# A change to a kernel

A Trainium2 kernel in raw Bass. Each change is traced through the code before it is run; then its result is given, and at the end why.

## The inputs

From the reference program:

~~~python
D_MODEL = 2048
BATCH = 1
SEQ = 256
DEPTH = 1
GRID_W = 64
MIX_WIDTH = D_MODEL
NA_WIDTH = D_MODEL // 4
NA_HEAD_DIM = 64
NA_HEADS = NA_WIDTH // NA_HEAD_DIM
NA_WIN_ROWS = 8
NA_WIN_COLS = 16
RW_WIDTH = 3 * D_MODEL // 8
RW_HEAD_DIM = 64
RW_HEADS = RW_WIDTH // RW_HEAD_DIM
DECAY_LORA = 64
ICLR_LORA = 64
GATE_LORA = 128
RET_WIDTH = MIX_WIDTH - NA_WIDTH - RW_WIDTH
RET_HEAD_DIM = 128
RET_HEADS = RET_WIDTH // RET_HEAD_DIM
RET_CHUNK = 128
NA_IN_COLS = 3 * NA_WIDTH
RW_IN_COLS = 3 * RW_WIDTH + 2 * DECAY_LORA + 2 * ICLR_LORA + GATE_LORA
RET_IN_COLS = 4 * RET_WIDTH
IN_COLS = NA_IN_COLS + RW_IN_COLS + RET_IN_COLS
D_FF = 4 * D_MODEL
NORM_EPS = 1e-6
LNX_EPS = 64e-5
kernel_name = 'hybrid_natten_rwkv7_retention_encoder'
_drawn_inputs = setup_inputs
def setup_inputs(seed: int = 0) -> dict:
    key = jax.random.key(seed)
    ks = jax.random.split(key, 24)
    f32 = jnp.float32
    def nrm(k, shape, scale):
        return jax.random.normal(k, shape, f32) * scale
    def gain(k, shape, base=1.0):
        return base + 0.05 * jax.random.normal(k, shape, f32)
    return {
        'x': nrm(ks[0], (BATCH, SEQ, D_MODEL), 1.0),
        'pre_mix_g': gain(ks[1], (DEPTH, D_MODEL)),
        'w_in': nrm(ks[2], (DEPTH, D_MODEL, IN_COLS), D_MODEL ** -0.5),
        'na_rpb': nrm(ks[3], (DEPTH, NA_HEADS, 2 * NA_WIN_ROWS - 1, 2 * NA_WIN_COLS - 1), 0.5),
        'rw_mu_prev': jax.random.uniform(ks[4], (DEPTH, RW_IN_COLS), f32, 0.0, 0.5),
        'rw_mu_next': jax.random.uniform(ks[5], (DEPTH, RW_IN_COLS), f32, 0.0, 0.5),
        'rw_w0': jax.random.uniform(ks[6], (DEPTH, 2, RW_WIDTH), f32, -4.0, 1.0),
        'rw_w2': nrm(ks[7], (DEPTH, 2, DECAY_LORA, RW_WIDTH), 0.5 * DECAY_LORA ** -0.5),
        'rw_a0': nrm(ks[8], (DEPTH, 2, RW_WIDTH), 0.5),
        'rw_a2': nrm(ks[9], (DEPTH, 2, ICLR_LORA, RW_WIDTH), 0.5 * ICLR_LORA ** -0.5),
        'rw_k_k': gain(ks[10], (DEPTH, RW_WIDTH), 0.85),
        'rw_k_a': gain(ks[11], (DEPTH, RW_WIDTH), 1.0),
        'rw_r_k': nrm(ks[12], (DEPTH, RW_HEADS, RW_HEAD_DIM), 0.1),
        'rw_g2': nrm(ks[13], (DEPTH, GATE_LORA, RW_WIDTH), GATE_LORA ** -0.5),
        'rw_lnx_g': gain(ks[14], (DEPTH, RW_WIDTH)),
        'rw_lnx_b': nrm(ks[15], (DEPTH, RW_WIDTH), 0.02),
        'w_out': nrm(ks[16], (DEPTH, MIX_WIDTH, D_MODEL), MIX_WIDTH ** -0.5),
        'post_mix_g': gain(ks[17], (DEPTH, D_MODEL)),
        'pre_mlp_g': gain(ks[18], (DEPTH, D_MODEL)),
        'w_up': nrm(ks[19], (DEPTH, D_MODEL, D_FF), D_MODEL ** -0.5),
        'w_down': nrm(ks[20], (DEPTH, D_FF, D_MODEL), D_FF ** -0.5),
        'post_mlp_g': gain(ks[21], (DEPTH, D_MODEL)),
    }
def setup_inputs(seed=0):
    import zlib
    import numpy as np
    out = dict(_drawn_inputs(seed))
    spreads = {}
    factors = {'rw_w2': 2.84, 'rw_k_k': 4.04, 'rw_lnx_b': 5.356}
    for name, (base, spread) in spreads.items():
        noise = np.random.default_rng([zlib.crc32(name.encode()), seed]).standard_normal(out[name].shape)
        drawn = base * np.exp(spread * noise) if base else spread * noise
        out[name] = __import__('jax').numpy.asarray(drawn.astype(out[name].dtype))
    for name, factor in factors.items():
        out[name] = (out[name] * factor).astype(out[name].dtype)
    return out
~~~

## The kernel

This version passes the check below. Parts that the changes do not touch are left out, as marked.

~~~python
from contextlib import ExitStack
import math
import numpy as np
import concourse.bass as bass
from concourse import mybir
ALU = mybir.AluOpType
ACT = mybir.ActivationFunctionType
F32 = mybir.dt.float32
F32R = mybir.dt.float32r
AX_X = mybir.AxisListType.X
P = 128
T = 256
TT = T // P
D = 2048
KT = D // P
NA_W, RW_W, RET_W = D // 4, 3 * D // 8, 3 * D // 8
NA_HEADS, NA_HD = NA_W // 64, 64
GRID_W, ROWS, WIN = 64, T // 64, 16
NA_T, RW_CT, RET_CT = 3 * NA_W // P, RW_W // P, RET_W // P
# ... lines 20 to 25 left out
C = 64
# ... lines 27 to 31 left out
HALF_KT = KT // 2
RAW = 4
# ... lines 34 to 37 left out
UP_H = OUT_H + 2 * KT
# ... lines 39 to 46 left out
GROUP_OF = {ct: n // 2 for n, ct in enumerate(RW_ORDER)}
# ... lines 48 to 57 left out
PLACE_OF = {tile: j for j, tile in enumerate(NR_ORDER)}
# ... lines 59 to 68 left out
    return tile if tile < NA_T else RW_T + tile
def token_half(g):
    j = 2 * (g - RW_GROUPS)
# ... lines 72 to 78 stand in the diff
MIX_GAPS = 1 + NA_T // 3 * ATTEND_GAPS + (RET_CT - NA_T // 3) * RETAIN_GAPS
MIX_DEPTHS = 19 * KT // 2
def depths_before():
    def spread(first, depths, gaps):
        return [first + depths * n // gaps for n in range(gaps)]
    tail = DEPTHS - MIX_DEPTHS - LAST_DEPTHS - TAIL_DEPTHS
    dense = DENSE_STEP * DENSE_GAPS
    done = spread(0, dense, DENSE_GAPS)
    done += spread(dense, tail - dense, RW_CT * TURN_GAPS)
    done += spread(tail, TAIL_DEPTHS, TAIL_GAPS)
    done += spread(tail + TAIL_DEPTHS, LAST_DEPTHS, 1)
    done += spread(DEPTHS - MIX_DEPTHS, MIX_DEPTHS, MIX_GAPS - 1)
# ... lines 91 to 102 left out
BLOCK_KT, BLOCK_T = 4, 4
# ... lines 104 to 119 left out
for _n, _w in (("g1", KT), ("g2", KT), ("mup", RW_T), ("mun", RW_T), ("w0", 2 * RW_CT), ("a0", 2 * RW_CT),
# ... lines 121 to 132 left out
def constants():
    c = np.zeros((P, CST_N), np.float32)
    late = np.zeros((P, LATE_N), np.float32)
    def put(name, a):
        dst, (lo, hi) = (c, CST[name]) if name in CST else (late, LATE[name])
        dst[:, lo:hi] = a.reshape(P, -1)
# ... lines 139 to 149 left out
    for d in range(2):
        for n, mask in enumerate((strict[d], incl[d], strict[d])):
# ... lines 152 to 172 left out
def layer(nc, x, pre_mix_g, w_in, na_rpb, rw_mu_prev, rw_mu_next, rw_w0, rw_w2, rw_a0, rw_a2, rw_k_k, rw_k_a,
          rw_r_k, rw_g2, rw_lnx_g, rw_lnx_b, w_out, post_mix_g, pre_mlp_g, w_up, w_down, post_mlp_g,
          cst_d, late_d, decay_d, vectors_d, x_t_d, out):
    with ExitStack() as ctx:
# ... lines 177 to 193 left out
        with nc.sbuf_tensor("arena_later", [P, ARENA - LATER], F32) as arena_later:
            pass
        spare = sb("spare", [P, 2, 2 * HELD - 2, HALF], F32R)
# ... lines 197 to 204 stand in the diff
        gate_bank = [bank[2], bank[4], bank[5]]
        def const(name):
            return cst[:, CST[name][0]:CST[name][1]]
        def vect(name):
            return vec[:, VEC[name][0]:VEC[name][1]]
# ... lines 210 to 230 left out
        sig_w = cut(X1, 2, T)
        rate = cut(X1 + 512, 2, T)
        kkn = cut(X1 + 1024, T)
        kk_sq = cut(X1 + 1280, T)
        w2s = cut(X1 + 1536, RW_W)
        a2s = cut(X1 + 2304, RW_W)
        z_wd = cut(X1 + 3072, T)
        z_ad = cut(X1 + 3328, T)
# ... lines 239 to 262 left out
        for q, at in enumerate((Q0, Q1)):
# ... lines 264 to 287 left out
        bias = cut(Q0, NA_HEADS, TT, T)
# ... lines 289 to 306 left out
        evens, odds = slice(0, C), slice(C, P)
# ... lines 308 to 343 left out
        s = {n: sem(n) for n in (
# ... lines 345 to 348 left out
            "lora_done", "lora_free", "wd_ready", "quarter_done", "eighth_done", "kk_sqd", "kk_summed", "kk_root", "kk_factor", "kk_spread", "kk_ready",
            "cum_ready", "exp_ready", "kb_ready", "bonus_in", "kd_scaled", "kd_ready", "kd_summed", "v_copied", "tilde_ready", "again_ready", "bm_done",
            "bkt_done", "vb_done", "bm_ready", "bkt_ready", "v_taken", "bonus_out", "query_ready", "zd_ready", "zt_ready", "zt_first", "unit_set", "p0_low", "p0_high",
# ... lines 352 to 363 left out
        def link(eng, counter, name, ins):
            counter[0] += 1
            ins.then_inc(s[name], 1)
            eng.wait_ge(s[name], counter[0])
        def run(pieces):
            for piece in pieces:
                piece()
        def nothing():
            pass
        def stage_a(gap, feed, tilde, products, level, chunk, starts, closing=(), tail=()):
            def turn(t):
                p = t % 2
# ... lines 376 to 389 stand in the diff
                        behind[3] = [feed(t + 2)[0]]
                else:
                    behind[4] = closing[0:2]
# ... lines 393 to 401 stand in the diff
                if n in starts:
                    run(named[starts[n]])
            for t in range(RW_CT):
                turn(t)
            for n in range(NC):
# ... lines 407 to 410 left out
                run(closing[2 + 2 * n:4 + 2 * n])
                gap()
# ... lines 413 to 420 stand in the diff
        def gap_of_turn(t, n):
            return DENSE_GAPS + t * TURN_GAPS + KEY_GAPS + 2 * n
# ... lines 423 to 425 left out
        def drained(eng, tile):
            eng.wait_ge(s["bank_free"], RW_GROUPS + PLACE_OF[tile] // 2 + 1)
        def place_free(eng, j):
            if j + 1 >= ZPAD_TILE:
                eng.wait_ge(s["pad_free"], PADS + RW_GROUPS)
            if AR_TILE <= j + 1 < MAIN_T:
                eng.wait_ge(s["y_done"], 4 * (AR_SLOT.index(2) + 1))
            if MAIN_T <= j < MAIN_T + 4:
# ... lines 434 to 440 stand in the diff
                eng.wait_ge(s["kd_summed"], RW_CT)
        def wide_of(g):
# ... lines 443 to 459 left out
        def backwards(tile, at):
            tokens = tile[:, at:at + GRID_W]
            steps = [list(pair) for pair in tokens.ap]
            last, count = steps[-1]
            return bass.AP(tensor=tokens.tensor, offset=tokens.offset + last * (count - 1),
                           ap=steps[:-1] + [[-last, count]])
# ... lines 466 to 474 left out
        place = {h: i for i, h in enumerate(SEQUENCE)}
# ... lines 476 to 485 left out
        def slot_free(eng, h):
            if spare_slot(h) is not None:
                eng.wait_ge(s["y_lo"], KT)
                if h >= DOWN_H:
                    eng.wait_ge(s["gemm_half"], UP_H)
            elif UP_H <= h < UP_H + 2:
                eng.wait_ge(s["held_free"], h - UP_H + 1)
            elif h == UP_H + 2:
                eng.wait_ge(s["gemm_half"], UP_H - 2 * HELD)
            elif h >= SPLIT:
                eng.wait_ge(s["gemm_half"], h - SPLIT + 1)
# ... lines 497 to 520 left out
        def raw_landed(eng, h):
            eng.wait_ge(raw_in[place[h] % RAW], 16 * (place[h] // RAW + 1))
# ... lines 523 to 525 left out
        def _(sp):
# ... lines 527 to 546 left out
            def fetch(h):
# ... lines 548 to 550 left out
                dst = raw[:, place[h] % RAW, :]
                if len(src.shape) == 3:
                    dst = dst.rearrange("p (k c) -> p k c", k=src.shape[1])
                sp.dma_start(dst, src).then_inc(raw_in[place[h] % RAW], 16)
            def fetch_first(half):
                kts = slice(half * BLOCK_KT // 2, (half + 1) * BLOCK_KT // 2)
                sp.dma_start(x_in[:, kts], x_t_d[:, kts]).then_inc(x_block_in[0] if half else s["first_x_in"], 16)
                dst = raw[:, 0, :].rearrange("p (k c) -> p k c", k=BLOCK_KT)
                sp.dma_start(dst[:, kts], source(0)[:, kts]).then_inc(raw_in[0] if half else s["first_raw_in"], 16)
# ... lines 560 to 563 left out
            for q in range(1, KT // BLOCK_KT):
                block = slice(q * BLOCK_KT, (q + 1) * BLOCK_KT)
# ... lines 566 to 576 left out
            for i in range(ROWS):
                half = GRID_W * (i % 2)
                for r in range(ROWS):
                    src = bass.AP(tensor=na_rpb.tensor, offset=(r - i + 7) * 31 + WIN - 1 - (GRID_W - 1),
                                  ap=[[1, GRID_W], [15 * 31, NA_HEADS], [1, GRID_W]])
                    dst = bias[half:half + GRID_W, :, i // 2, r * GRID_W:(r + 1) * GRID_W]
                    sp.dma_start(dst, src).then_inc(s["bias_in"], 16)
# ... lines 584 to 600 left out
            for t in range(TT):
                for c, (lo, hi) in enumerate(PIECES[t]):
# ... lines 603 to 606 left out
        def _(pool):
            for _ in range(2):
                pool.sem_inc(s["relu_free"], 1)
            pool.wait_ge(s["h_lo"], KT)
# ... lines 611 to 617 stand in the diff
                    pool.wait_ge(s["tilde_ready"], 2 * t + d)
                    pool.tensor_tensor(bn, kkn, rate[:, d], ALU.mult).then_inc(s["kb_ready"], 1)
                def first():
# ... lines 621 to 630 left out
                def queries(d):
                    pool.wait_ge(s["kk_ready"], t + 1)
# ... lines 633 to 644 left out
                return [first, nothing, nothing, bonus_and_queries, lambda: key_rate(1), nothing, nothing, lambda: queries(1),
                        nothing]
# ... lines 647 to 656 left out
            def gap():
                done = DONE[at["gap"]]
                while at["scale"] < RW_GROUPS and complete(at["scale"]) + SCALE_LAG <= done:
                    scale_z(at["scale"])
                    at["scale"] += 1
                at["gap"] += 1
            def products(t, p, steps, early):
# ... lines 664 to 667 left out
                def first_inverse(d):
                    pool.wait_ge(s["bm_ready"], 4 * t + (2 * d + 2))
                    half = slice(d * NC, (d + 1) * NC)
                    if d == 0:
                        pool.wait_ge(s["query_ready"], 2 * t + 2)
                        for e in range(2):
                            h = slice(e * C, e * C + C)
# ... lines 675 to 682 left out
                def unit_columns(d):
                    pool.wait_ge(s["zt_first"], 2 * t + (d + 1))
                    half, kept = slice(d * NC, (d + 1) * NC), slice((1 - d) * C // 2, (2 - d) * C // 2)
# ... lines 686 to 688 left out
                steps[0]()
                gap()
                run(early[0])
# ... lines 692 to 742 left out
        def _(dve):
# ... lines 744 to 777 left out
            def coefficients():
                nxt(dve.tensor_scalar(small[:, 64:64 + RW_T], vect("mup"), -1.0, 1.0, ALU.mult, ALU.add))
                dve.tensor_tensor(small[:, 64:64 + RW_T], small[:, 64:64 + RW_T], vect("mun"), ALU.subtract).then_inc(
                    s["coef_ready"], 1)
                dve.tensor_scalar(small[:, 32:32 + RW_CT], vect("ka"), -1.0, 1.0, ALU.mult, ALU.add)
                dve.tensor_scalar(small[:, 48:48 + RW_CT], vect("kk"), -1.0, None, ALU.mult).then_inc(s["coef_ready"], 1)
# ... lines 784 to 812 left out
            def shift(g):
                tiles = group_tiles(g)
                dve.wait_ge(s["bank_free"], g + 1)
                for mu, at in (("mup", 0), ("mun", 2)):
                    for j, n in enumerate(tiles):
                        ct = RW_ORDER[n]
                        z = z_of(ct)
                        last = dve.scalar_tensor_tensor(z, zpad[:, g % PADS, j, at:at + T], vect(mu)[:, ct:ct + 1], z,
# ... lines 821 to 826 left out
            def shift_step(g, step):
# ... lines 828 to 835 left out
                last = dve.scalar_tensor_tensor(z, zpad[:, g % PADS, n - tiles[0], 2 * late:2 * late + T],
                                                vect(("mup", "mun")[late])[:, ct:ct + 1], z, ALU.mult, ALU.add)
# ... lines 838 to 843 left out
            shift_at = {gap_of_turn(i // len(LEVELS), i % len(LEVELS)): one for i, one in enumerate(late_steps)}
            at = {"gap": 0, "lo": BLOCK_H, "shift": 0, "sum": 0, "nr": RW_GROUPS}
            def gap():
                done = DONE[at["gap"]]
                while at["shift"] < WHOLE_SHIFTS and max(complete(at["shift"]) + SHIFT_LAG, SHIFT_FROM + 8 * at["shift"]) <= done:
                    shift(at["shift"])
                    at["shift"] += 1
                while at["sum"] < RW_GROUPS and complete(at["sum"]) + SUM_LAG <= done:
                    sum_z(at["sum"])
                    at["sum"] += 1
                while at["nr"] < GROUPS and complete(at["nr"]) + DRAIN_LAG <= done:
                    if wide_of(at["nr"]) is None:
                        scaled_nr(at["nr"])
                    at["nr"] += 1
                while at["lo"] < OUT_H + 2 and HALF_KT * (at["lo"] - SPLIT + 1) + LO_LAG <= reached(at["gap"]):
                    lo(at["lo"])
                    at["lo"] += 1
                if at["gap"] in shift_at:
                    shift_step(*shift_at[at["gap"]])
                if at["gap"] == NORM_GAP - 2:
                    add_squares(KT // BLOCK_KT - 1)
                    total_squares()
                if at["gap"] == NORM_GAP + 2:
                    row_factor()
                at["gap"] += 1
            def crossed(dst, src, name):
                half = slice(NC, 2 * NC)
                for e in range(2):
                    h, o = slice(e * C, e * C + C), slice((1 - e) * C, (2 - e) * C)
                    last = dve.transpose(dst[o, half].rearrange("p n t -> p (n t)"),
                                         src[h, half].rearrange("p n t -> p (n t)"))
                last.then_inc(s[name], 1)
            def transposed(dst, src, d, name):
                half = slice(d * NC, (d + 1) * NC)
                dve.transpose(dst[:, half].rearrange("p n t -> p (n t)"), src[:, half].rearrange("p n t -> p (n t)")).then_inc(
                    s[name], 1)
            def feed(t):
                def kk_factor():
                    dve.wait_ge(s["kk_root"], t + 1)
                    nxt(dve.tensor_scalar(kk_f, kk_f, 1e-12, None, ALU.max))
                    dve.reciprocal(kk_f, kk_f).then_inc(s["kk_factor"], 1)
                def kk_norm():
                    dve.wait_ge(s["kk_spread"], t + 1)
                    dve.wait_ge(s["kb_ready"], 2 * t)
                    dve.wait_ge(s["query_ready"], 2 * t)
# ... lines 889 to 902 stand in the diff
                    if d == 0:
                        dve.tensor_tensor(ce, cs, s_i, ALU.subtract).then_inc(s["cum_ready"], 1)
# ... lines 905 to 917 left out
                return [nothing, lambda: sums(0), lambda: keys(0), nothing, nothing, lambda: sums(1), nothing, nothing,
                        lambda: keys(1)]
            def products(t, p, steps, early):
                r_i, v_i = zr[:, t], zv[:, t]
                def bonus():
                    dve.wait_ge(s["kd_summed"], t + 1)
                    dve.scalar_tensor_tensor(tmp, tmp, vect("rk")[:, t:t + 1], r_i, ALU.mult, ALU.mult).then_inc(
# ... lines 925 to 932 left out
                def first_inverse(d):
                    half = slice(d * NC, (d + 1) * NC)
                    if d:
                        dve.wait_ge(s["bm_ready"], 4 * t + 4)
                        for e in range(2):
                            h, o = slice(e * C, e * C + C), slice((1 - e) * C, (2 - e) * C)
# ... lines 939 to 947 left out
                def take_bonus():
                    dve.wait_ge(s["vb_done"], t + 1)
                    dve.wait_ge(s["v_taken"], t + 1)
                    dve.tensor_tensor(r_i, bank[2][:, T:2 * T], v_i, ALU.mult).then_inc(s["bonus_out"], 1)
# ... lines 952 to 956 left out
                steps[0]()
                gap()
                run(early[0])
                mask_products(1)
                steps[1]()
# ... lines 962 to 964 left out
                run(early[1])
                take_bonus()
# ... lines 967 to 976 stand in the diff
                    dve.wait_ge(s["p1_done"], 10 * t + (2 * n + d + 1))
                    p_ps = bank[4 + d][:, 0:T // 2].rearrange("p (n t) -> p n t", t=C // 2)
# ... lines 979 to 987 left out
                def take_q(d):
                    if n == len(LEVELS) - 1:
                        return
                    half = slice(d * NC, (d + 1) * NC)
# ... lines 992 to 1005 left out
                run(steps[:1])
                gap()
                run(between)
                take_q(0)
                take_q(1)
                run(steps[1:])
# ... lines 1012 to 1014 left out
                run(behind)
            def chunk(b, q, n):
                g_ps, y_ps = (bank[e][:, 0:2 * C].rearrange("p (d v) -> p d v", d=2) for e in range(2))
                both = slice(n, 2 * NC - n, 2 * NC - 1 - 2 * n)
# ... lines 1019 to 1037 left out
                def add_y():
# ... lines 1039 to 1043 left out
                    order = slice(NC - 1 - n, n + 1, 2 * n - NC + 1)
# ... lines 1045 to 1048 left out
                return nothing, u, state_and_y
            def norm_steps(tiles, count):
                cols = slice(tiles.start * NC, tiles.stop * NC)
# ... lines 1052 to 1076 left out
            def take_turned(t):
                dve.wait_ge(s["yt_done"], t // 2 + 1)
                dve.tensor_scalar(y_rw[:, t], yt_bank[t // 2][:, (t % 2) * T:(t % 2 + 1) * T], vect("lg")[:, t:t + 1],
                                  vect("lb")[:, t:t + 1], ALU.mult, ALU.add).then_inc(s["yt_taken"], 1)
# ... lines 1081 to 1096 left out
            def maxima(i):
# ... lines 1098 to 1100 left out
                dve.tensor_tensor(sx.rearrange("p e t k -> p e (t k)"), psum[:, 2:4],
                                  bias[:, 2 * i:2 * i + 2].rearrange("p e t k -> p e (t k)"), ALU.add).then_inc(
# ... lines 1103 to 1292 left out
        def _(act):
            act.wait_ge(s["eps_set"], 1)
            act.activation(small[:, 241:242], eps, ACT.Sqrt)
            def split_x(first, end):
                act.wait_ge(x_block_in[first // BLOCK_KT] if end > BLOCK_KT // 2 else s["first_x_in"], 16)
                for k in range(first, end):
                    act.activation(act_hi[:, k], x_in[:, k], ACT.Copy, scale=vect("g1")[:, k:k + 1]).then_inc(s["h_hi"], 1)
# ... lines 1300 to 1302 left out
            def row_root():
                act.wait_ge(s["x_summed"], 1)
                act.activation(row_scale, bank[5][:, 0:T], ACT.Sqrt, bias=eps, scale=1.0 / D).then_inc(s["row_root"], 1)
                act.activation(token_factor, bank[5][:, T:T + 2 * TT].rearrange("p (t a) -> p t a", a=2)[:, :, 0], ACT.Sqrt,
                               bias=eps, scale=1.0 / D).then_inc(s["token_root"], 1)
# ... lines 1308 to 1312 left out
            def first_hi(half):
                act.wait_ge(raw_in[0] if half else s["first_raw_in"], 16)
                cols = slice(half * HALF // 2, (half + 1) * HALF // 2)
# ... lines 1316 to 1326 left out
            def to_zs(g):
                tiles = group_tiles(g)
                act.wait_ge(s["z_scaled"], g + 1)
                for j, n in enumerate(tiles):
# ... lines 1331 to 1359 left out
            def gap():
                done = DONE[at["gap"]]
                while at["copy"] < RW_GROUPS and complete(at["copy"]) + DRAIN_LAG <= done:
                    copy_z(at["copy"])
                    at["copy"] += 1
                while at["wide"] < GROUPS and complete(at["wide"]) + DRAIN_LAG <= done:
                    if wide_of(at["wide"]) is not None:
                        by_token(at["wide"])
                    at["wide"] += 1
                while at["hi"] < OUT_H + 2 and HALF_KT * (at["hi"] - SPLIT + 1) + HI_LAG <= reached(at["gap"]):
                    hi(at["hi"])
                    at["hi"] += 1
                while at["drain"] < RW_GROUPS and drain_due(at["drain"]) <= done:
                    to_zs(at["drain"])
                    at["drain"] += 1
                if at["gap"] == NORM_GAP - 2:
                    squares(KT // BLOCK_KT - 1)
                if at["gap"] == NORM_GAP + 1:
                    row_root()
                at["gap"] += 1
            def feed(t):
                def square():
                    act.wait_ge(s["pad_free"], PADS + 1 + GROUP_OF[K_(t)])
                    act.wait_ge(s["kk_summed"], t)
                    act.activation(kk_sq, zk[:, t], ACT.Square, scale=vect("kk")[:, t:t + 1]).then_inc(s["kk_sqd"], 1)
                def root():
                    act.wait_ge(s["kk_summed"], t + 1)
                    act.wait_ge(s["kk_spread"], t)
                    act.activation(kk_f, bank[2][:, 0:2 * TT], ACT.Sqrt).then_inc(s["kk_root"], 1)
# ... lines 1389 to 1408 stand in the diff
                    act.wait_ge(s["tilde_ready"], 2 * t)
                    act.wait_ge(s["lora_free"], 4 * t + 4)
                    for e in range(2):
                        act.activation(kd[:, e], rate[:, e], ACT.Identity, bias=small[:, 32 + t:33 + t],
                                       scale=vect("ka")[:, t:t + 1]).then_inc(s["kd_scaled"], 1)
# ... lines 1414 to 1433 left out
                return [key_scales, lambda: decays(0), nothing, nothing, lambda: again(0), nothing, lambda: decays(1), nothing,
                        lambda: again(1)]
            def products(t, p, steps, early):
# ... lines 1437 to 1439 left out
                steps[0]()
                gap()
                run(early[0])
                steps[1]()
                gap()
                run(early[1])
# ... lines 1446 to 1451 left out
                last.then_inc(s["v_taken"], 1)
                act.wait_ge(s["bkt_done"], t + 1)
                for e in range(2):
                    act.activation(bkt[p][:, e], bank[4 + e].rearrange("p (n k) -> p n k", k=C), ACT.Copy).then_inc(
                        s["bkt_ready"], 1)
# ... lines 1457 to 1465 stand in the diff
                    act.activation(az[p][:, d * NC:(d + 1) * NC],
                                   bank[4 + d][:, T:2 * T].rearrange("p (n t) -> p n t", t=C),
                                   ACT.Copy).then_inc(s["z_ready"], 1)
                run(steps[:1])
                gap()
                if n == len(LEVELS) - 1:
                    take_inverse(0)
                    take_inverse(1)
                    run(steps[1:])
                    run(between)
                else:
                    run(between)
                    run(steps[1:])
                gap()
                run(behind)
            def chunk(b, q, n):
                g_ps, y_ps = (bank[e][:, 0:2 * C].rearrange("p (d v) -> p d v", d=2) for e in range(2))
                both = slice(n, 2 * NC - n, 2 * NC - 1 - 2 * n)
# ... lines 1484 to 1490 left out
                def y():
# ... lines 1492 to 1495 left out
                    order = slice(n, NC - n, NC - 1 - 2 * n)
# ... lines 1497 to 1499 left out
            def root(tiles, count):
# ... lines 1501 to 1507 left out
            stage_a(gap, feed, tilde, products, level, chunk, ACT_STARTS,
                    closing=[nothing] * 5 + [lambda: root(slice(0, RW_CT - 1), 1)],
# ... lines 1510 to 1512 left out
            root(slice(RW_CT - 1, RW_CT), 2)
            gap()
            def gate_heads(first, end):
# ... lines 1516 to 1522 left out
                act.activation(s_, g_, ACT.Sigmoid).then_inc(s["silu_sig"], 1)
# ... lines 1524 to 1585 left out
            def half_squares(j, src, out, base, rs, count, sums_done, part_done, root_done):
# ... lines 1587 to 1589 left out
                if j == 0:
                    act.activation(rs, total, ACT.Identity, bias=eps, scale=1.0 / D).then_inc(s[part_done], 1)
                else:
                    act.wait_ge(s[part_done], count + 1)
                    act.activation(rs, total, ACT.Sqrt, bias=rs, scale=1.0 / D).then_inc(s[root_done], 1)
            def out_square(stage, t, c):
# ... lines 1596 to 1611 left out
                if c < len(PIECES[t]) - 1:
                    act.activation(rs, total, ACT.Identity, bias=rs if c else eps, scale=1.0 / D).then_inc(
                        s["ypart_done"], 1)
                else:
                    act.activation(rs, total, ACT.Sqrt, bias=rs, scale=1.0 / D).then_inc(s["yroot_done"], 1)
# ... lines 1617 to 1629 left out
            for k in range(KT):
# ... lines 1631 to 1633 left out
                act.activation(act_hi[:, k], norm_place(k), ACT.Copy, scale=vect("g2")[:, k:k + 1]).then_inc(s["h_hi"], 1)
# ... lines 1635 to 1672 left out
        def _(pe):
# ... lines 1674 to 1708 left out
            def block_slot(h):
                q, pair = h // 2, h % 2
                blocks = [(q * BLOCK_KT + i, 2 * pair + j, (2 * i + j) * P) for i in range(BLOCK_KT) for j in range(2)]
                for half in ((blocks[:BLOCK_KT], blocks[BLOCK_KT:]) if h == 0 else (blocks,)):
                    early = h == 0 and half[0][0] == 0
                    pe.wait_ge(s["first_hi"] if early else s["hi_half"], h + 1)
# ... lines 1715 to 1719 left out
                    pe.wait_ge(s["first_lo"] if early else s["lo_half"], h + 1)
# ... lines 1721 to 1732 left out
            def by_tokens(first, x, end):
# ... lines 1734 to 1741 left out
                for slot, t in dict.fromkeys(turn for turn, _ in units):
                    h, mine = 2 * (RW_T + first) + slot, [k for turn, k in units if turn == (slot, t)]
                    tokens = slice(t * P, (t + 1) * P)
                    dst = bank[6 + (q + t) % 2] if count == 4 else bank[6 + q % 2][:, t * width:(t + 1) * width]
# ... lines 1746 to 1749 left out
                    for k in mine:
                        kt = slot * kts + k
                        w = w_hi[:, h % SPLIT, k * width:(k + 1) * width]
                        pe.matmul(dst, act_lo[:, kt, tokens], w, start=kt == 0 and (t == 0 or count == 4), stop=False,
                                  skip_group_check=count != 4)
                        pe.matmul(dst, act_hi[:, kt, tokens], w, start=False, stop=False, skip_group_check=count != 4)
                    if t == 0 and mine[0] == 0:
                        pe.wait_ge(s["lo_half"], h + 1)
                    for k in mine:
                        kt = slot * kts + k
                        last = pe.matmul(dst, act_hi[:, kt, tokens], w_lo[:, h % SPLIT, k * width:(k + 1) * width],
# ... lines 1761 to 1766 left out
            def gap():
                g = at_gap[0]
                x = DONE[g]
                if g == NORM_GAP:
                    row_sum()
                while x < DONE[g + 1]:
                    n, kt = x // KT, x % KT
                    end = min((x // HALF_KT + 1) * HALF_KT, DONE[g + 1])
                    q = group_of_tile(n)
                    first = group_tiles(q)[0] == n
                    if x < BLOCK_T * KT:
                        block_slot(x // HALF_KT)
                        x = end
                        continue
                    if wide_of(q) is not None:
                        by_tokens(wide_of(q), x, end)
                        x = end
                        continue
                    if kt == 0 and first and q < RW_GROUPS + 2:
                        pe.wait_ge(s["z_summed"], min(q, RW_GROUPS) - 1)
                    elif kt == 0 and first:
                        pe.wait_ge(s["bank_free"], q - 1)
                    if n < RW_T:
                        assert kt % HALF_KT == 0 and end - x == HALF_KT
                        up_high(rw_bank(n), x // HALF_KT, range(kt, kt + HALF_KT))
                        up_low(rw_bank(n), x // HALF_KT, range(kt, kt + HALF_KT), stop=kt > 0).then_inc(s["gemm_half"], 1)
                        x = end
                        continue
                    depths(bank[6 + q % 2][:, 0:T] if first else bank[6 + q % 2][:, T:2 * T], x // HALF_KT,
                           range(kt, kt + end - x))
                    x = end
                at_gap[0] += 1
            def feed(t):
                def kk_sum():
                    if t == 0:
                        pe.wait_ge(s["consts_in"], 16)
                    pe.wait_ge(s["kk_sqd"], t + 1)
                    pe.wait_ge(s["lora_free"], 4 * t)
                    for a in range(TT):
                        last = pe.matmul(bank[2][:, 2 * a:2 * a + 2], kk_sq[:, a * P:(a + 1) * P], ones,
                                         start=True, stop=True)
                    last.then_inc(s["kk_summed"], 1)
                def spread():
                    pe.wait_ge(s["kk_factor"], t + 1)
                    for a in range(TT):
                        for e in range(2):
                            last = pe.matmul(kk_wide[e * C:e * C + C, a],
                                             kk_f[:, 2 * a + e:2 * a + e + 1].broadcast_to([P, C]), ident, start=True,
                                             stop=True)
                    last.then_inc(s["kk_spread"], 1)
                def lora():
                    if t == 0:
                        pe.wait_ge(s["wd_ready"], 1)
# ... lines 1820 to 1834 stand in the diff
                def key_products(d):
                    pe.wait_ge(s["tilde_ready"], 2 * t + (d + 1))
                    pe.wait_ge(s["query_ready"], 2 * t + (d + 1))
                    pe.wait_ge(s["again_ready"], 2 * t + (d + 1))
                    for c in range(NC):
                        for e in range(2):
                            h = slice(e * C, e * C + C)
# ... lines 1842 to 1844 left out
                def bonus_and_v():
                    pe.wait_ge(s["v_copied"], t + 1)
                    pe.wait_ge(s["bonus_in"], t + 1)
                    if t < RW_CT - 1:
                        pe.wait_ge(s["kk_root"], t + 2)
# ... lines 1850 to 1852 left out
                    for c in range(NC):
                        for e in range(2):
                            h, o = slice(e * C, e * C + C), slice((1 - e) * C, (2 - e) * C)
# ... lines 1856 to 1860 left out
                steps[0]()
                gap()
                run(early[0])
                pe.wait_ge(s["bm_ready"], 4 * t + 2)
                key_products(1)
                steps[1]()
                gap()
                run(early[1])
                bonus_and_v()
                pe.wait_ge(s["bm_ready"], 4 * t + 4)
                for d in range(2):
                    for c in range(NC):
                        for e in range(2):
                            h = slice(e * C, e * C + C)
                            last = pe.transpose(bank[4 + e][:, (d * NC + c) * C:(d * NC + c + 1) * C],
                                                bk[h, d, c, e * C:e * C + P], ident[h, h])
                last.then_inc(s["bkt_done"], 1)
# ... lines 1878 to 1889 stand in the diff
                    for m in range(NC):
                        for d in range(2):
                            for e in range(2):
                                h, o = slice(e * C, e * C + C), slice((1 - e) * C, (2 - e) * C)
# ... lines 1894 to 1901 stand in the diff
                        last = pe.matmul(dst, bms[p][h, (2 * d + e) * NC + m, h], src, start=True, stop=True)
                        if m == NC - 1 and e == 1:
                            last.then_inc(s["p1_done"], 1)
# ... lines 1905 to 1922 left out
                run(steps[:1])
                gap()
                run(between)
                make_q()
                run(steps[1:])
                gap()
                run(behind)
            def chunk(b, q, n):
# ... lines 1931 to 1933 left out
                def v_part(m):
                    slot = (0, 1) if m < 2 else (1, 0)
                    for d in range(2):
                        c = (m, NC - 1 - m)[d]
                        for e in range(2):
                            h, o = slice(e * C, e * C + C), slice((1 - e) * C, (2 - e) * C)
# ... lines 1940 to 1943 left out
                def g():
# ... lines 1945 to 1950 left out
                    if n == 0:
                        pe.wait_ge(s["v_taken"], b + 1)
# ... lines 1953 to 1955 left out
                    if n:
                        pe.wait_ge(s["s_ready"], 3 * b + n)
                        pe.wait_ge(s["v_part"], 3 * b + n)
                        for d in range(2):
                            for e in range(2):
                                h = slice(e * C, e * C + C)
# ... lines 1962 to 1964 left out
                def u():
                    pe.wait_ge(s["g_ready"], 4 * b + (n + 1))
                    for d in range(2):
                        for e in range(2):
                            h = slice(e * C, e * C + C)
# ... lines 1970 to 2168 left out
            for n in range(FF_T):
# ... lines 2170 to 2178 left out
                b, h, early, late = 2 * (q % 2) + n % 2, UP_H + 2 * n, range(HALF_KT), range(HALF_KT, KT)
# ... lines 2180 to 2188 left out
                else:
                    up_high(b, h, early)
                    up_low(b, h, early).then_inc(s["gemm_half"], 1)
# ... lines 2192 to 2219 left out
~~~

## The check

Each version is built for the chip and then run in the instruction-level simulator with its race detector on. The run must end, and the outputs must be finite and agree with the reference within bounds. A version can fail by a data race, a semaphore race, a deadlock, NaN or inf, wrong values, a read of memory that it has not written, or a refusal by the build. The simulator fills memory that was never written with NaN and refuses most reads of bytes that still belong to an earlier tile. The race detector takes semaphore waits and drains, with what follows from them, as order. Queue order serves between TensorE's matmuls and transposes, except in the row-tile case below; on another engine it does not order a compute instruction's write after an earlier compute instruction's read, whatever the distance. It also counts as data races, when nothing orders them, two engines on one PSUM bank and 32-partition quadrant, reads included; two matmuls from different row tiles of one tiling mode into one bank and quadrant; and two Pool instructions in which different Q7 cores both read or both write the same 16 partitions, the cores being counted from each operand's start partition. A wait on an engine's compute instruction covers its earlier compute instructions. Most reads of SBUF or PSUM bytes last written under another tensor's name are refused, padding included.

## Change 1, to the kernel above

~~~diff
--- before.py
+++ after.py
@@ -72,7 +72,7 @@
     return j >= 0 and WIDE.get(j) == 4
 DEPTHS = KT * W_IN_T
 DENSE_STEP, DENSE_GAPS = 8, 2 * RW_T
-KEY_GAPS = 4
+KEY_GAPS = 3
 TURN_GAPS, TAIL_GAPS = KEY_GAPS + 2 * len(LEVELS), 3 * NC
 TAIL_DEPTHS, LAST_DEPTHS = 4 * TAIL_GAPS, 24
 ATTEND_GAPS, RETAIN_GAPS = 4, 2
@@ -197,8 +197,9 @@
         spare_hi, spare_lo = spare[:, 0], spare[:, 1]
         psum = ctx.enter_context(nc.psum_tensor("psum", [P, 8, 512], F32))
         bank = [psum[:, b] for b in range(8)]
-        LORA_BANK = [2, 4]
-        kk_wide = bank[5].rearrange("p (a t) -> p a t", a=2)[:, :, P:T]
+        lora_half = [bank[2][:, T:2 * T], bank[2][:, 0:T], bank[2][:, T:2 * T], bank[2][:, 0:T]]
+        LORA_PARTS = [(0,), (1, 2), (3,)]
+        kk_wide = bank[2][:, 0:T].rearrange("p (a t) -> p a t", a=2)
         scores = psum[:, 2:4].rearrange("p e (t k) -> p e t k", t=TT)
         ONT_BANK = [2, 3, 7]
         yt_bank = [bank[2], bank[4], bank[5]]
@@ -376,14 +377,15 @@
                 steps = [step for n in range(NC) for step in chunk(t - 1, 1 - p, n)] if t else [nothing] * 3 * NC
                 early, between, behind = [()] * KEY_GAPS, [()] * 5, [()] * 5
                 if t < RW_CT - 1:
-                    square, root, factor, lora, norm = feed(t + 1)
+                    square, root, factor, lora, lora_mid, lora_end, norm = feed(t + 1)
                     tl = tilde(t + 1, 1 - p)
-                    early = [(root,), (factor,), (lora, norm), (tl[0],)]
+                    early = [(root,), (factor,), (lora, norm)]
+                    behind[0] = (lora_end, tl[0])
                     if own_queries(t + 1):
-                        between = [(), (tl[1],), tl[2:5], tl[5:7], tl[7:9]]
+                        between = [(lora_mid,), (tl[1],), tl[2:5], tl[5:7], tl[7:9]]
                     else:
-                        between = [(), (tl[1],), (tl[2],), (tl[5],), (tl[6],)]
-                        behind = [(), (), (), tl[3:5], tl[7:9]]
+                        between = [(lora_mid,), (tl[1],), (tl[2],), (tl[5],), (tl[3], tl[4], tl[6])]
+                        behind[4] = tl[7:9]
                     if t == 0:
                         square()
                     if t < RW_CT - 2:
@@ -393,9 +395,9 @@
                 products(t, p, steps[:KEY_GAPS], early)
                 for n in range(len(LEVELS)):
                     level(t, p, n, steps[KEY_GAPS + 2 * n:KEY_GAPS + 2 * n + 2], between[n], behind[n])
-            square, root, factor, lora, norm = feed(0)
+            square, root, factor, lora, lora_mid, lora_end, norm = feed(0)
             tl = tilde(0, 0)
-            named = {"square": (square,), "root": (root,), "factor": (factor,), "lora": (lora,),
+            named = {"square": (square,), "root": (root,), "factor": (factor,), "lora": (lora,), "lora_mid": (lora_mid,), "lora_end": (lora_end,),
                      "norm": (norm,), "sums_0": tl[0:2], "keys_0": tl[2:5], "sums_1": tl[5:7], "keys_1": tl[7:9]}
             for n in range(DENSE_GAPS):
                 gap()
@@ -413,8 +415,8 @@
                 state()
                 run(tail[n:n + 1])
                 gap()
-        PE_STARTS = {20: "root", 23: "lora"}
-        FIRST = {18: "square", 21: "root", 22: "factor", 24: "norm", 25: "lora"}
+        PE_STARTS = {20: "root", 23: "lora", 25: "lora_mid", 26: "lora_end"}
+        FIRST = {18: "square", 21: "root", 22: "factor", 24: "norm", 25: "lora", 26: "lora_mid", 27: "lora_end"}
         DVE_STARTS = FIRST | {28: "sums_0", 32: "keys_0", 34: "sums_1", 38: "keys_1"}
         ACT_STARTS = FIRST | {30: "sums_0", 33: "keys_0", 36: "sums_1", 39: "keys_1"}
         POOL_STARTS = FIRST | {29: "sums_0", 31: "keys_0", 35: "sums_1", 37: "keys_1"}
@@ -434,7 +436,7 @@
                 eng.wait_ge(s["bonus_out"], j - MAIN_T + 2)
                 eng.wait_ge(s["v_copied"], j - MAIN_T + 2)
             if MAIN_T + 4 <= j < MAIN_T + 6:
-                eng.wait_ge(s["lora_done"], RW_CT)
+                eng.wait_ge(s["lora_done"], 3 * RW_CT)
             if j >= MAIN_T + 6:
                 eng.wait_ge(s["tilde_ready"], 2 * RW_CT)
                 eng.wait_ge(s["query_ready"], 2 * RW_CT)
@@ -611,7 +613,7 @@
             pool.dma_start(w2s, rw_w2.rearrange("l d r c -> (l d r) c")).then_inc(s["lora_in"], 16)
             pool.dma_start(a2s, rw_a2.rearrange("l d r c -> (l d r) c")).then_inc(s["lora_in"], 16)
             def feed(t):
-                return [nothing] * 5
+                return [nothing] * 7
             def tilde(t, p):
                 def key_rate(d):
                     pool.wait_ge(s["kk_ready"], t + 1)
@@ -889,14 +891,14 @@
                     dve.scalar_tensor_tensor(kkn.rearrange("p (a t) -> p a t", a=TT),
                                              zk[:, t].rearrange("p (a t) -> p a t", a=TT), small[:, 48 + t:49 + t],
                                              kk_wide, ALU.mult, ALU.mult).then_inc(s["kk_ready"], 1)
-                return [nothing, nothing, kk_factor, nothing, kk_norm]
+                return [nothing, nothing, kk_factor, nothing, nothing, nothing, kk_norm]
             def tilde(t, p):
                 r_i = zr[:, t]
                 def sums(d):
                     s_i = sig_w[:, d]
                     if t == 0 and d == 0:
                         dve.wait_ge(s["consts_in"], 16)
-                    dve.wait_ge(s["lora_free"], 4 * t + (3 - 2 * d))
+                    dve.wait_ge(s["lora_free"], 4 * t + 2 * d + 1)
                     dve.wait_ge(s["exp_ready"], 6 * t + 3 * d)
                     dve.tensor_tensor_scan(cs, keep, s_i, 0.0, ALU.mult, ALU.add).then_inc(s["cum_ready"], 1)
                     dve.wait_ge(s["cum_ready"], 5 * t + (2 * d + 1))
@@ -967,10 +969,7 @@
                 first_transposed(1)
                 steps[2]()
                 gap()
-                steps[3]()
                 run(early[2])
-                gap()
-                run(early[3])
             def level(t, p, n, steps, between, behind):
                 def take_p(d):
                     half, new = slice(d * NC, (d + 1) * NC), slice(d * C // 2, (d + 1) * C // 2)
@@ -1389,20 +1388,24 @@
                     if t == 0:
                         act.wait_ge(s["pad_free"], PADS + 1)
                         act.activation(z_wd, z_wd, ACT.Tanh).then_inc(s["wd_ready"], 1)
+                def lora_part(m):
+                    act.wait_ge(s["lora_done"], 3 * t + m + 1)
+                    for i in LORA_PARTS[m]:
+                        dst, bias_name = (sig_w, "w0") if i % 2 == 0 else (rate, "a0")
+                        d = i // 2
+                        act.activation(dst[:, d], lora_half[i], ACT.Sigmoid,
+                                       bias=vect(bias_name)[:, d * RW_CT + t:d * RW_CT + t + 1]).then_inc(s["lora_free"], 1)
                 def lora():
                     act.activation(small[:, 241:242], eps, ACT.Sigmoid)
                     act.wait_ge(s["cum_ready"], 5 * t)
                     act.wait_ge(s["kb_ready"], 2 * t)
-                    act.wait_ge(s["lora_done"], t + 1)
-                    for d in (1, 0):
-                        for n, (dst, bias_name) in enumerate(((sig_w, "w0"), (rate, "a0"))):
-                            act.activation(dst[:, d], bank[LORA_BANK[d]][:, n * T:(n + 1) * T], ACT.Sigmoid,
-                                           bias=vect(bias_name)[:, d * RW_CT + t:d * RW_CT + t + 1]).then_inc(
-                                s["lora_free"], 1)
+                    lora_part(0)
+                def lora_end():
+                    lora_part(2)
                     if t == RW_CT - 1:
                         act.wait_ge(s["pad_free"], PADS + RW_GROUPS)
                         act.activation(z_gd, z_gd, ACT.Sigmoid)
-                return [square, root, nothing, lora, nothing]
+                return [square, root, nothing, lora, lambda: lora_part(1), lora_end, nothing]
             def tilde(t, p):
                 def key_scales():
                     act.wait_ge(s["kd_summed"], t)
@@ -1457,9 +1460,6 @@
                 steps[2]()
                 gap()
                 run(early[2])
-                steps[3]()
-                gap()
-                run(early[3])
             def level(t, p, n, steps, between, behind):
                 def take_inverse(d):
                     act.wait_ge(s["q_done"], 10 * t + (2 * n + d + 1))
@@ -1820,15 +1820,19 @@
                         pe.wait_ge(s["lora_in"], 32)
                     pe.wait_ge(s["kk_root"], t + 1)
                     pe.wait_ge(s["bonus_out"], t)
-                    pe.wait_ge(s["bkt_ready"], 2 * t)
-                    for n, (w_s, z_s) in enumerate(((w2s, z_wd), (a2s, z_ad))):
-                        for d in range(2):
-                            h = slice(d * C, (d + 1) * C)
-                            last = pe.matmul(bank[LORA_BANK[d]][:, n * T:(n + 1) * T], w_s[h, t * P:(t + 1) * P],
-                                             z_s[h], start=True, stop=True)
+                    pe.wait_ge(s["v_taken"], t)
+                    spread()
+                    lora_part(0)
+                def lora_part(m):
+                    if m == 1:
+                        pe.wait_ge(s["kk_ready"], t + 1)
+                    pe.wait_ge(s["lora_free"], 4 * t + (0, 1, 3)[m])
+                    for i in LORA_PARTS[m]:
+                        w_s, z_s = (w2s, z_wd) if i % 2 == 0 else (a2s, z_ad)
+                        h = slice(i // 2 * C, (i // 2 + 1) * C)
+                        last = pe.matmul(lora_half[i], w_s[h, t * P:(t + 1) * P], z_s[h], start=True, stop=True)
                     last.then_inc(s["lora_done"], 1)
-                    spread()
-                return [nothing, kk_sum, nothing, lora, nothing]
+                return [nothing, kk_sum, nothing, lora, lambda: lora_part(1), lambda: lora_part(2), nothing]
             def tilde(t, p):
                 return [nothing] * 9
             def products(t, p, steps, early):
@@ -1878,12 +1882,7 @@
                 steps[2]()
                 gap()
                 run(early[2])
-                steps[3]()
-                gap()
-                run(early[3])
                 pe.wait_ge(s["bkt_ready"], 2 * t + 2)
-                if t < RW_CT - 1:
-                    pe.wait_ge(s["lora_free"], 4 * (t + 1) + 2)
             def level(t, p, n, steps, between, behind):
                 final = n == len(LEVELS) - 1
                 def tiles():
@@ -1894,8 +1893,6 @@
                                 yield m, d, e, h, o if d else h
                 def make_p():
                     pe.wait_ge(s["zd_ready"], 10 * t + (2 * n + 2))
-                    if n == 0 and t < RW_CT - 1:
-                        pe.wait_ge(s["kk_ready"], t + 2)
                     for m, d, e, h, to in tiles():
                         dst = packed(bank[4 + d][to, m * C // 2:(m + 1) * C // 2], n)
                         src = new_columns(zd[h, d * NC + m], d, n)
~~~

### Trace

**Step 1. Hunks in order.**
- `KEY_GAPS` goes from 4 to 3, so `TURN_GAPS` goes from 14 to 13. `LEVELS` has five entries, from the `[()] * 5` lists.
- `LORA_BANK = [2, 4]` goes. `lora_half` places four outputs in bank 2 (upper, lower, upper, lower half), and `LORA_PARTS` is (0), (1,2), (3). `kk_wide` moves from bank 5 columns 128:256 and 384:512 to bank 2 columns 0:256.
- `stage_a`: `feed` yields seven pieces; `lora_mid` runs in level 0's `between`, and `lora_end` with `tl[0]` in level 0's `behind`.
- Start tables gain `lora_mid` and `lora_end`.
- `place_free`: `lora_done` count becomes `3 * RW_CT`.
- Pool's `feed` has seven entries.
- DVE: `feed` has seven entries; `sums(d)` waits `lora_free` 4t+2d+1; the fourth products gap goes.
- ACT: `lora_part(m)` with `lora_done` 3t+m+1; the fourth gap goes.
- PE: `lora` runs `spread()` then `lora_part(0)`; `bkt_ready` wait becomes `v_taken`; `lora_part(1)` waits `kk_ready`. The `lora_free` wait and level 0's `kk_ready` wait go.

**Step 2. Gap and step counts.** Do the chunk steps still fit? From `ROWS, WIN = 64, T // 64...` only T matters: T / C = 4 chunks, so `steps` has 12 entries. Products take 0 to 2; level n takes 3+2n and 4+2n. Level 4 takes 11 and the absent 12; `run(steps[:1])` and `run(steps[1:])` accept a short slice. Every engine's products now run steps 0, 1, 2 and three gaps. The counts agree across DVE, ACT and PE. Pool's deleted part is not visible, but it calls through the same lists.

Dense depths are 8 * 2 * RW_T = 16 * RW_T, which is all RW tiles, so the `assert` on half tiles for `n < RW_T` is met only in the unchanged dense gaps.

**Step 3. Semaphore counts of the LoRA.** ACT frees in the order i = 0, 1, 2, 3, which is sig d0, rate d0, sig d1, rate d1. `sums(0)` needs sig d0 at 4t+1, and `sums(1)` needs sig d1 at 4t+3: both match `4 * t + 2 * d + 1`. `key_scales` waits 4t+4. PE increments `lora_done` once per part, three per t; ACT waits 3t+1, 3t+2, 3t+3; the end count is 3 * RW_CT. All consistent.

PE reuse: part 1 writes i=1 into the lower half and i=2 into the upper half after `lora_free` 4t+1 (i=0 read) and `kk_ready` t+1 (DVE read of `kk_wide`). Part 2 writes i=3 into the lower half after 4t+3, where i=1 and i=2 have both been read. Between parts, PE and ACT therefore alternate on bank 2.

**Step 4. Deadlock at the start.** PE runs `lora` after gap 23, `lora_mid` after 25, `lora_end` after 26. `lora_mid` needs DVE's `norm` (24) and ACT's `lora` (25). Those engines' gaps up to 25 ask for matmuls at most `DONE[25]`-deep, which PE issued before reaching the wait. `lora_end` needs ACT's `lora_mid` after gap 26, and PE has run gap 26. In the turns, PE's `lora_mid` in level 0 needs ACT's and DVE's early[2], both ahead of their level 0. No cycle shows.

**Step 5. Bank 2's earlier users in a turn.** Turn t runs `lora` of t+1 in early[2]. It waits `kk_root` t+2, `bonus_out` t+1 and `v_taken` t+1. `take_bonus` reads `bank[2][:, T:2 * T]` and increments `bonus_out`, so that read is covered. `kk_root` covers ACT's read of the column sums in bank 2. `spread` also waits `kk_factor`. Bank 2 is clear when `spread` starts.

Banks 4 and 5 in the levels no longer hold LoRA data or `kk_wide`, so the removed waits lose their reason; `bkt_ready` 2t+2 stays.

**Step 6. Bank 2 between `spread` and `kk_norm`.** Now take the new neighbours. On PE:
`last.then_inc(s["kk_spread"], 1)`, then at once `lora_part(0)`: `pe.wait_ge(s["lora_free"], 4 * t + 0)`, then `pe.matmul(lora_half[0], ...)` into bank 2 columns 256:512.
On DVE, `kk_norm` waits `kk_spread` t+1, `kb_ready` 2t and `query_ready` 2t, then reads `kk_wide`, bank 2 columns 0:256.

Is the matmul ordered with that read? For t = 0: PE's wait is `lora_free` >= 0, already true. DVE's is `kk_spread` >= 1, raised by the last spread matmul, before the LoRA matmul; kb and query waits are 0. The increment covers earlier PE instructions, not the next one. The other direction would need PE to wait `kk_ready`, and that exists only under `if m == 1`. So nothing orders part 0's write against DVE's read.

For t = 1: `lora_free` >= 4 was reached in the previous feed; `kb_ready` 2 and `query_ready` 2 belong to the previous tile. The same gap stands. The last, t = RW_CT - 1, is alike.

**Step 7. Do disjoint columns save it?** The spread writes `kk_wide[e*C:e*C+C, a]` for e = 0, 1, and the DVE read takes all 128 partitions. The LoRA matmul's stationary slice has P = 128 columns, so its output also covers all four quadrants. The Trainium skill's PSUM page says a TensorE write and a VectorE read on one bank and quadrant collide even at disjoint columns, and that guarding must be by bank × quadrant. The check counts this as a data race. Columns 0:256 against 256:512 do not help.

**Step 8. ACT against DVE on the same bank.** ACT's `lora` waits `cum_ready` 5t, `kb_ready` 2t and `lora_done` 3t+1, then reads `lora_half[0]` in bank 2. None of these depends on DVE's `kk_norm` of this t, and DVE waits for no `lora_free` of this t before it. Two reads by different engines in one bank and quadrant are unordered, a second instance of the same fault. The `kk_ready` wait of part 1 orders only later accesses.

**Step 9. Remaining places.** Pool's `key_rate` reads `rate[:, d]` behind `kk_ready` and `tilde_ready`; the wait on the LoRA for d = 0 would be in the left-out lines around `first`, so nothing is claimed. Operands are legal: the LoRA's matmul outputs are 256 fp32 columns inside one bank, and DVE's `scalar_tensor_tensor` takes one PSUM tensor. Values would be right if accesses were only by address, since each half is written and read in order.

**Step 10. Weighing.** Shapes, counts and the wait graph hold. The fault met first is in feed(0): DVE's read of `kk_wide` in bank 2 is ordered neither with PE's `lora_part(0)` matmul nor with ACT's sigmoid read there. It lies in the ordering itself, on every tile, so the race detector is expected to report a PSUM bank conflict before any output is compared.

Verdict before the run: it fails with a data race (chance of passing: 5 in 100).

### Result

The version failed with a data race.

~~~text
PsumBankConflict: PSUM bank conflict (core 0): DVE READ(psum) and the earlier PE WRITE(psum) both use PSUM bank 2, partitions 0-31, and nothing orders them: the earlier instruction is PE instruction #399 and engine DVE is only synchronized with PE instructions through #398.
Prior Instruction I-7039 :  PE Matmult wait:S[lora_free]>=0 out=[dt.float32@psum_set+1280:[[4096, 128], [1, 256]]] in=[dt.float32@arena_set+14080:[[24704, 64], [1, 256]], dt.float32@arena_set+12544:[[24704, 64], [1, 128]]] start_tensor_calc=True stop_tensor_calc=True tile_size=(64, 128) tile_position=(0, 0)  update:S[lora_done]++1
Current Instruction I-1644 : DVE TensorScalarPtr wait:S[query_ready]>=0 out=[dt.float32@arena_set+12032:[[24704, 128], [1, 256]]] in=[dt.float32@arena_set+1536:[[24704, 128], [1, 256]], dt.float32@small_set+48:[[256, 128], [1, 1]], dt.float32@psum_set+1024:[[4096, 128], [1, 256]]] op0=AluOpType.mult reverse0=False op1=AluOpType.mult reverse1=False apply_transpose=False is_tensor_scalar_addr=False is_scalar_tensor_tensor=True is_tensor_tensor_scan=False negate_second_output=False  update:S[kk_ready]++1
~~~

## Trying a fix

Step 6 found it: PE #399 is `lora_part(0)`, at 1280 in bank 2, against DVE's `kk_wide` read at 1024. Part 0 needs `kk_ready`, which also cures step 8. Separately, part 1's outputs 1 and 2 use different row tiles in bank 2; regroup them by direction.

~~~diff
--- before.py
+++ after.py
@@ -199,5 +199,5 @@
         bank = [psum[:, b] for b in range(8)]
         lora_half = [bank[2][:, T:2 * T], bank[2][:, 0:T], bank[2][:, T:2 * T], bank[2][:, 0:T]]
-        LORA_PARTS = [(0,), (1, 2), (3,)]
+        LORA_PARTS = [(0, 1), (2,), (3,)]
         kk_wide = bank[2][:, 0:T].rearrange("p (a t) -> p a t", a=2)
         scores = psum[:, 2:4].rearrange("p e (t k) -> p e t k", t=TT)
@@ -416,5 +416,5 @@
                 run(tail[n:n + 1])
                 gap()
-        PE_STARTS = {20: "root", 23: "lora", 25: "lora_mid", 26: "lora_end"}
+        PE_STARTS = {20: "root", 23: "lora", 24: "norm", 25: "lora_mid", 26: "lora_end"}
         FIRST = {18: "square", 21: "root", 22: "factor", 24: "norm", 25: "lora", 26: "lora_mid", 27: "lora_end"}
         DVE_STARTS = FIRST | {28: "sums_0", 32: "keys_0", 34: "sums_1", 38: "keys_1"}
@@ -1823,9 +1823,8 @@
                     pe.wait_ge(s["v_taken"], t)
                     spread()
-                    lora_part(0)
                 def lora_part(m):
-                    if m == 1:
+                    if m == 0:
                         pe.wait_ge(s["kk_ready"], t + 1)
-                    pe.wait_ge(s["lora_free"], 4 * t + (0, 1, 3)[m])
+                    pe.wait_ge(s["lora_free"], 4 * t + (0, 2, 3)[m])
                     for i in LORA_PARTS[m]:
                         w_s, z_s = (w2s, z_wd) if i % 2 == 0 else (a2s, z_ad)
@@ -1833,5 +1832,5 @@
                         last = pe.matmul(lora_half[i], w_s[h, t * P:(t + 1) * P], z_s[h], start=True, stop=True)
                     last.then_inc(s["lora_done"], 1)
-                return [nothing, kk_sum, nothing, lora, lambda: lora_part(1), lambda: lora_part(2), nothing]
+                return [nothing, kk_sum, nothing, lora, lambda: lora_part(1), lambda: lora_part(2), lambda: lora_part(0)]
             def tilde(t, p):
                 return [nothing] * 9
~~~

PE's part 0 now follows DVE's read, and ACT follows part 0 through `lora_done`. Outputs 0 and 1 share a row tile; output 2 follows ACT's read of both through `lora_free` 4t+2, and output 3 follows 4t+3. Counts stay three and four per tile. At the start PE waits after gap 24, where DVE's norm sits, so a cycle is unlikely. The left-out users of bank 2 and the changed gap schedule remain the main risks. Chance of passing: 77 in 100.

The patched version passed the check.

The run confirms a passing version with no deadlock; it was not run on a chip. The patch cures both orders and keeps the three gaps of products and the bank 2 layout. It gives up the unordered overlap of output 0 with DVE's `kk_norm`. Output 2 now waits for ACT's reads of outputs 0 and 1; in the failing version it waited for ACT's read of output 0 alone, and ACT read output 1 only after both matmuls of part 1. The regrouping was not tested alone, and no message named the row tiles. No other printed place needs mending.

## Why change 1 failed

Rule: two engines on one bank and quadrant need an order, whichever columns they use (the check; the Trainium skill's PSUM page says the same). In the passing kernel, LoRA used banks 2 and 4 and `kk_wide` bank 5, so these two accesses never shared a bank.

A second rule applies to part 1, though no run reported it: two matmuls from different row tiles of one tiling mode may not meet in one bank and quadrant, and queue order does not serve there. Output 1 reads rows 0:64 and output 2 rows 64:128. `LORA_BANK[d]` had kept the directions in separate banks; the patch puts ACT's read of output 1 between them.

A chip could be harmed: the PSUM page reports `PSUM_COLLISION` and mostly wrong reads when the accesses overlap in time, and nothing in the failing version prevents that. Not run there.

The trace in hindsight. The forecast was right, and by the real cause: Steps 6 and 7 hold and decide the case.

Step 2 misquotes: "`ROWS, WIN = 64, T // 64...`" should be `GRID_W, ROWS, WIN = 64, T // 64, 16`, so ROWS is 4 and WIN 16. The 12 steps are unaffected. Step 2 also speaks of Pool's deleted part, but the diff deletes nothing there: its only Pool hunk changes `feed`, and Pool's `products` stays as it was.

Step 8's second fault, ACT's read beside DVE's, is not named by the message. The patched version lacks it: ACT's `lora_done` wait now follows PE's `kk_ready` wait.

Steps 3 and 9 passed over the row tiles of outputs 1 and 2, which the failing version issues back to back into bank 2. No run shows that fault by itself.

The failing run does not settle Step 4's absence of deadlock. The patched version ends, but with other waits and one more PE start. Step 2 on Pool and Step 9 on `key_rate` rested on left-out lines.

To carry over. When a change moves an intermediate into a PSUM bank that the next matmul also writes, look for an order between the reader and that matmul, by bank and quadrant. It may be a wait by PE on the reader's completion, or a chain of waits through other engines that leads to it. A wait placed only on a later part leaves the first matmul open. When matmuls are gathered into one bank, compare their row tiles too.
